# A change to a kernel

A Trainium2 kernel in Tile for eight cores. Each change is traced through the code before it is run; then its result is given, and at the end why.

## The inputs

From the reference program:

~~~python
D_MODEL = 1024
BATCH = 1
SEQ = 512
DEPTH = 1
N_META = 16
CHUNK = 128
PAD = CHUNK - N_META
RET_HEADS = 4
RET_DK = D_MODEL // RET_HEADS
RET_DV = 2 * RET_DK
SB_HEADS = D_MODEL // 64
SB_DH = 64
D_FF = -(-8 * D_MODEL // (3 * 256)) * 256
ROPE_BASE = 10000.0
NORM_EPS = 1e-6
GN_EPS = 1e-5
PROJ_SPLIT = (
    RET_HEADS * RET_DK,
    RET_HEADS * RET_DK,
    RET_HEADS * RET_DV,
    RET_HEADS * RET_DV,
    SB_HEADS * SB_DH,
    SB_HEADS * SB_DH,
    SB_HEADS * SB_DH,
    D_MODEL,
    D_MODEL,
)
PROJ_WIDTH = sum(PROJ_SPLIT)
kernel_name = "hybrid_retention_stickbreaking_block"
_drawn_inputs = setup_float32
def setup_float32(seed: int = 0) -> dict:
    key = jax.random.key(0)
    ks = jax.random.split(key, 12)
    f32 = jnp.float32
    nrm = lambda k, shape, fan: jax.random.normal(k, shape, f32) * (fan ** -0.5)
    gain = lambda k: 1.0 + 0.02 * jax.random.normal(k, (DEPTH, D_MODEL), f32)
    return {
        "x": jax.random.normal(ks[0], (BATCH, SEQ, D_MODEL), f32),
        "meta_tokens": jax.random.normal(ks[1], (N_META, D_MODEL), f32),
        "w_in": nrm(ks[2], (DEPTH, D_MODEL, PROJ_WIDTH), D_MODEL),
        "w_ret_out": nrm(ks[3], (DEPTH, RET_HEADS * RET_DV, D_MODEL), RET_HEADS * RET_DV),
        "w_sb_out": nrm(ks[4], (DEPTH, SB_HEADS * SB_DH, D_MODEL), SB_HEADS * SB_DH),
        "w_out": nrm(ks[5], (DEPTH, D_MODEL, D_MODEL), D_MODEL),
        "w_ffn_in": nrm(ks[6], (DEPTH, D_MODEL, 2 * D_FF), D_MODEL),
        "w_ffn_out": nrm(ks[7], (DEPTH, D_FF, D_MODEL), D_FF),
        "norm_mix_pre": gain(ks[8]),
        "norm_mix_post": gain(ks[9]),
        "norm_ffn_pre": gain(ks[10]),
        "norm_ffn_post": gain(ks[11]),
    }
def setup_float32(seed=0):
    import zlib
    import numpy as np
    out = dict(_drawn_inputs(seed))
    spreads = {}
    factors = {'norm_mix_post': 3.466, 'norm_ffn_pre': 3.518, 'norm_ffn_post': 4.904}
    for name, (base, spread) in spreads.items():
        noise = np.random.default_rng([zlib.crc32(name.encode()), seed]).standard_normal(out[name].shape)
        drawn = base * np.exp(spread * noise) if base else spread * noise
        out[name] = __import__('jax').numpy.asarray(drawn.astype(out[name].dtype))
    for name, factor in factors.items():
        out[name] = (out[name] * factor).astype(out[name].dtype)
    return out
def setup_inputs():
    return {k: jnp.asarray(v).astype(jnp.bfloat16) for k, v in setup_float32(0).items()}
~~~

## The kernel

This version passes the check below. Parts that the changes do not touch are left out, as marked.

~~~python
import numpy as np
import ml_dtypes
from concourse import mybir, bass
AF = mybir.ActivationFunctionType
ALU = mybir.AluOpType
BF = mybir.dt.bfloat16
F32 = mybir.dt.float32
ALL = [list(range(8))]
NEG = -1.0e30
def input_shard_spec():
    return {}
def _tables():
    bf = ml_dtypes.bfloat16
    half = 128
    inv = 10000.0 ** (-np.arange(half, dtype=np.float64) / half)
    pos = np.concatenate([np.arange(512) + 16, np.arange(16)]).astype(np.float64)
    ang = inv[:, None] * pos[None, :]
    rot = np.concatenate([np.cos(ang), np.sin(ang)], axis=1)
    decay = np.zeros((4, 128, 1024))
    s = np.arange(128)[:, None].astype(np.float64)
    t = np.arange(512)[None, :].astype(np.float64)
    for h in range(4):
        lg = np.log1p(-(2.0 ** (-5.0 - h)))
        decay[h, :, :512] = np.where(t >= s, np.exp(lg * np.maximum(t - s, 0)), 0.0) / 16.0
        decay[h, :16, 512:] = np.exp(lg * (16 + t - s[:16])) / 16.0
    i = np.arange(128)
    ident = np.eye(128)
# ... lines 28 to 38 stand in the diff
    rot_np, decay_np, mats_np = _tables()
    rot_d = nc.inline_tensor(rot_np, name="rot_tab")
    decay_d = nc.inline_tensor(decay_np, name="decay_tab")
    mats_d = nc.inline_tensor(mats_np, name="mats_tab")
    pid = nc.sync.partition_id()
    head = pid // 2
    x, meta = ins["x"], ins["meta_tokens"]
# ... lines 46 to 58 stand in the diff
            return ps.tile(list(shape), dt, name="bank", tag="bank")
# ... lines 60 to 69 stand in the diff
        nc.gpsimd.memset(xm[:], 0.0)
        nc.scalar.dma_start(out=xm[0:16, :], in_=meta[:, :])
        nc.scalar.dma_start(out=xm[32:48, :], in_=meta[:, :])
        ident, tri, nones, mask = (mats[:, i, :] for i in range(4))
        trim = mats[:64, 4, 0:64]
        nonem = (mats[:, 4, 64:128], mats[:, 5, 0:64])
        gpre = T([128, 8], BF, "gpre")
        nc.scalar.dma_start(out=gpre[:], in_=ins["norm_mix_pre"][0, :].rearrange("(k p) -> p k", p=128))
        def wload(name, col0, n, mult):
            t = T([128, 8, n], BF, name)
            load(out=t[:], in_=w_in[0, :, bass.ds(mult * n + col0, n)].rearrange("(k p) c -> p k c", p=128))
            return t
        w_sq = wload("w_sq", 6144, 128, pid)
        w_sk = wload("w_sk", 7168, 128, pid)
        w_sv = wload("w_sv", 8192, 128, pid)
        w_rk = wload("w_rk", 1024, 256, head)
        w_rq = wload("w_rq", 0, 256, head)
        rot = T([128, 2, 528], BF, "rot")
        load(out=rot[:], in_=rot_d[:, :].rearrange("p (a t) -> p a t", a=2))
        w_rv = wload("w_rv", 2048, 256, pid)
        dec = T([128, 2, 512], BF, "dec")
        load(out=dec[:], in_=decay_d[bass.ds(head, 1), :, :].rearrange("o p (a t) -> p (o a) t", a=2))
# ... lines 92 to 104 stand in the diff
        load(out=w_so[:], in_=ins["w_sb_out"][0].rearrange("(k p) c -> p k c", p=128))
        w_ro = T([128, 16, 1024], BF, "w_ro")
        for a in range(2):
            load(out=w_ro[:, 8 * a:8 * a + 8, :], in_=ins["w_ret_out"][0, 1024 * a:1024 * a + 1024, :].rearrange("(k p) c -> p k c", p=128))
        w_o = T([128, 8, 1024], BF, "w_o")
        load(out=w_o[:], in_=ins["w_out"][0, :, :].rearrange("(k p) c -> p k c", p=128))
        nhalf = T([128, 8], F32, "nhalf")
        nc.gpsimd.memset(nhalf[:], -0.5)
        hnT = T([128, 8, 560], BF, "hnT")
        junk = T([128, 1024], BF, "junk")
        junk2 = T([128, 1024], BF, "junk2")
        gpf = T([128, 8], F32, "gpf")
        nc.vector.tensor_copy(gpf[:], gpre[:])
        tiny = T([128, 1], F32, "tiny")
        nc.gpsimd.memset(tiny[:], 0.0)
# ... lines 120 to 123 left out
        pairm = T([128, 128], F32, "pairm")
        pts = [P((128, 2, 512), BF) for _ in range(4)]
        ptm = P((128, 8, 48), BF)
        def square(eng, src, p, c):
            if eng == "a":
                nc.scalar.activation(junk[:p], src, AF.Square, accum_out=ssq[:p, c:c + 1])
            else:
                nc.vector.scalar_tensor_tensor(junk2[:p], src, 1.0, src, op0=ALU.mult, op1=ALU.mult, accum_out=ssq[:p, c:c + 1])
        for c in range(4):
            for k in range(8):
                nc.tensor.transpose(pts[k // 2][:, k % 2, 128 * c:128 * c + 128], xs[:, c, 128 * k:128 * k + 128], ident)
        for k in range(8):
            nc.tensor.transpose(ptm[:, k, :], xm[:, 128 * k:128 * k + 128], ident[:48, :48])
        square("a", xs[:, 0, :], 128, 0)
        square("d", xs[:, 1, :], 128, 1)
        square("a", xs[:, 2, :], 128, 2)
        for k in range(8):
            if k % 2 == 0:
                nc.scalar.activation(hnT[:, k, 0:512], pts[k // 2][:, k % 2, :], AF.Copy, scale=gpf[:, k:k + 1])
            else:
                nc.vector.tensor_scalar(hnT[:, k, 0:512], pts[k // 2][:, k % 2, :], gpf[:, k:k + 1], None, op0=ALU.mult)
        square("d", xs[:, 3, :], 128, 3)
        square("a", xm[:], 48, 4)
# ... lines 147 to 152 stand in the diff
        nc.vector.tensor_scalar(ms5[:], ssq[:], 1.0 / 1024, 1e-6, op0=ALU.mult, op1=ALU.add)
        nc.gpsimd.tensor_tensor(rs5[:], ms5[:], nhalf[:, 0:5], op=ALU.pow)
        def projT(w, lo, with_meta=False):
            b = P()
            for k in range(8):
                nc.tensor.matmul(b[:], lhsT=w[:, k, lo:lo + 128], rhs=hnT[:, k, 0:512], start=k == 0, stop=k == 7)
            m = None
            if with_meta:
                m = P((128, 16))
                for k in range(8):
                    nc.tensor.matmul(m[:], lhsT=w[:, k, lo:lo + 128], rhs=hnT[:, k, 512:528], start=k == 0, stop=k == 7)
            return b, m
        def vproj(w, n, mm):
            per = 512 // n
            out = []
            for g in range(4 // per):
                b = P((128, per, n))
                for i in range(per):
                    c = g * per + i
                    for k in range(8):
                        nc.tensor.matmul(b[:, i, :], lhsT=hnT[:, k, 128 * c:128 * c + 128], rhs=w[:, k, :], start=k == 0, stop=k == 7)
                out.append(b)
            m = P((mm, n))
            for k in range(8):
                nc.tensor.matmul(m[:], lhsT=hnT[:, k, 512:512 + mm], rhs=w[:, k, :], start=k == 0, stop=k == 7)
            return out, m
        def pairproj(wa, wb):
            out = []
            for g in range(2):
                b = P((128, 4, 128))
                for i in range(4):
                    t0 = 64 * (4 * g + i)
                    for k in range(8):
                        for a, w in ((0, wa), (1, wb)):
                            nc.tensor.matmul(b[64 * a:64 * a + 64, i, :], lhsT=hnT[:, k, t0:t0 + 64], rhs=w(k), start=k == 0, stop=k == 7)
# ... lines 188 to 202 stand in the diff
        br = P()
        bk, m = projT(w_sk, 0, True)
        for c in range(4):
            nc.tensor.matmul(br[:, 128 * c:128 * c + 128], lhsT=rs5[:, c:c + 1].to_broadcast([128, 128]), rhs=identf[:], start=True, stop=True)
        brm = P((128, 16))
        nc.tensor.matmul(brm[:], lhsT=rs5[:16, 4:5].to_broadcast([16, 128]), rhs=identf[:16, :16], start=True, stop=True)
        nc.scalar.activation(rsb[:], br[:], AF.Copy)
        rsbm = T([128, 16], F32, "rsbm")
        nc.scalar.activation(rsbm[:], brm[:], AF.Copy)
        nc.vector.tensor_tensor(rsq[:], rs5[:], rs5[:], op=ALU.mult)
        sqT = T([128, 512], BF, "sqT")
        nc.vector.scalar_tensor_tensor(sqT[:], bq[:], 0.125, rsb[:], op0=ALU.mult, op1=ALU.mult)
        skT = T([128, 512], BF, "skT")
        nc.vector.tensor_tensor(skT[:], bk[:], rsb[:], op=ALU.mult)
        skm = T([128, 64], BF, "skm")
# ... lines 218 to 227 left out
        def q0(j):
            return max(j - 1, 0) * 128
        def nrow(j):
            return 16 if j == 0 else 128
# ... lines 232 to 234 left out
        spaT = T([128, 14, 512], BF, "spaT")
        sp, aT = spaT[:, 0:7, :], spaT[:, 7:14, :]
        def view(t, h, j, lo, hi):
            i, c = where[h, j]
            return t[:, i, c + lo - q0(j):c + hi - q0(j)]
        def zmm(group, tiles, final):
            todo = [(t, e) for t, i in zip(tiles, group) for e in banks[i]]
            todo.sort(key=lambda te: te[1][2])
            for t, (h, j, lo) in todo:
                n = 512 - q0(j)
                k0 = 128 * (j - 1)
                nc.tensor.matmul(t[:, lo:lo + n], lhsT=skT[64 * h:64 * h + 64, k0:k0 + 128], rhs=sqT[64 * h:64 * h + 64, q0(j):512], start=lo == 0, stop=False)
            for t, (h, j, lo) in todo:
                nc.tensor.matmul(t[:, lo:lo + 128], lhsT=ident, rhs=mask, start=False, stop=final and (lo > 0 or j != 2))
        def soft(group):
            tiles = [P() for _ in group]
            zmm(group, tiles, True)
            for t, i in zip(tiles, group):
                nc.scalar.activation(sp[:, i, 0:wide[i]], t[:, 0:wide[i]], AF.Softplus)
        def zmeta(stop):
# ... lines 255 to 263 stand in the diff
        r3 = T([128, 2, 512], BF, "r3")
        r2 = T([128, 2, 512], BF, "r2")
        r1 = T([128, 2, 512], BF, "r1")
        for h in range(2):
            for dst, j, src in ((r3, 3, None), (r2, 2, r3), (r1, 1, r2)):
                a0, a1 = q0(j), q0(j) + 128
                nc.vector.tensor_copy(dst[:, h, a0:a1], view(sp, h, j, a0, a1))
                other = view(sp, h, 4, 384, 512) if src is None else src[:, h, a1:512]
                nc.vector.tensor_tensor(dst[:, h, a1:512], view(sp, h, j, a1, 512), other, op=ALU.add)
        def attn(group):
            tiles = [P() for _ in group]
            zmm(group, tiles, False)
            for t, i in zip(tiles, group):
                for h, j, lo in banks[i]:
                    n = 512 - q0(j)
                    nc.tensor.matmul(t[:, lo:lo + n], lhsT=tri, rhs=sp[:, i, lo:lo + n], start=False, stop=j == 4)
                    if j < 4:
                        src, t0 = {1: (r2, 128), 2: (r3, 256), 3: (None, 384)}[j]
                        rhs = view(sp, h, 4, 384, 512) if src is None else src[:, h, t0:512]
                        nc.tensor.matmul(t[:, lo + t0 - q0(j):lo + n], lhsT=nones, rhs=rhs, start=False, stop=j != 2)
                nc.scalar.activation(aT[:, i, 0:wide[i]], t[:, 0:wide[i]], AF.Exp)
        def attn_meta():
            t = zmeta(False)
            nc.tensor.matmul(t[:64, :], lhsT=trim, rhs=sp[:64, 6, :], start=False, stop=False)
            for h in range(2):
                nc.tensor.matmul(t[:64, :], lhsT=nonem[h], rhs=r1[:, h, :], start=False, stop=h == 1)
            nc.scalar.activation(aT[:64, 6, :], t[:64, :], AF.Exp)
        kraw = T([128, 2, 528], BF, "kraw")
        qraw = T([128, 2, 512], BF, "qraw")
        def rkp(i):
            b, m = projT(w_rk, 128 * i, True)
            nc.scalar.activation(kraw[:, i, 0:512], b[:], AF.Copy)
            nc.vector.tensor_copy(kraw[:, i, 512:528], m[:])
        def rqp(i):
            b, _ = projT(w_rq, 128 * i)
            nc.scalar.activation(qraw[:, i, :], b[:], AF.Copy)
# ... lines 300 to 339 stand in the diff
        for j in (1, 2, 3, 4):
            for h in range(2):
                nc.tensor.matmul(yb[64 * h:64 * h + 64, q0(j):512], lhsT=sv[:, j, 64 * h:64 * h + 64],
# ... lines 343 to 369 stand in the diff
            bank = P((128, 2, 128))
            for ii in range(2):
# ... lines 372 to 523 stand in the diff
~~~

## The check

Each version is built for the chip and then run in the instruction-level simulator with its race detector on. The run must end, and the outputs must be finite and agree with the reference within bounds. A version can fail by a data race, a semaphore race, a deadlock, NaN or inf, wrong values, a read of memory that it has not written, or a refusal by the build. The simulator fills memory that was never written with NaN and refuses most reads of bytes that still belong to an earlier tile. Tile gives a tile its slot at its first write; tiles of one tag take their slots in the order in which the code first writes them, while other ready work may be reordered; a deadlock over slots is found when the kernel is built.

## Change 1, to the kernel above

~~~diff
--- before.py
+++ after.py
@@ -28,11 +28,12 @@
     tri = -(i[:, None] >= i[None, :]).astype(np.float64)
     ones = -np.ones((128, 128))
     mask = np.where(i[:, None] >= i[None, :], NEG, 0.0)
+    quad = (i[:, None] % 32 == i[None, :] % 32).astype(np.float64)
     pair = (i[:, None] % 64 == i[None, :] % 64).astype(np.float64)
     seg = lambda n: np.concatenate([np.full((n, 16), v) for v in (1, 0, 2, 0)], axis=1)
     trim = np.zeros((128, 64))
     trim[0:16, 0:16] = trim[32:48, 32:48] = tri[:16, :16]
-    mats = np.concatenate([ident, tri, ones, mask, trim, -1.0 * (seg(128) == 1), -1.0 * (seg(128) == 2), np.zeros((128, 64)), pair], axis=1)
+    mats = np.concatenate([ident, tri, ones, mask, trim, -1.0 * (seg(128) == 1), -1.0 * (seg(128) == 2), np.zeros((128, 64)), pair, quad], axis=1)
     return rot.astype(bf), decay.astype(bf), mats.astype(bf)
 def kernel(tc, ins, outs):
     nc = tc.nc
@@ -46,13 +47,13 @@
     w_in = ins["w_in"]
     import contextlib
     with contextlib.ExitStack() as es:
-        es.enter_context(tc.manual_schedule(engines={mybir.EngineType.PE, mybir.EngineType.Activation, mybir.EngineType.DVE, mybir.EngineType.Pool}))
+        es.enter_context(tc.manual_schedule(engines={mybir.EngineType.PE, mybir.EngineType.Activation, mybir.EngineType.DVE, mybir.EngineType.Pool, mybir.EngineType.SP}))
         pool = es.enter_context(tc.sbuf_pool(name="sb", bufs=1))
         ps = es.enter_context(tc.psum_pool(name="ps", bufs=8))
-        tags = {"rn": "w_sq", "th": "w_sq", "u": "w_sk", "sgx": "w_sk", "sgo": "w_sv", "gown": "xm", "qraw": "rsb", "hn2": "ysT", "res": "ysT", "h2T": "skT", "ysnd": "rot", "traw": "dec", "tg": "dec", "aall": "w_rv", "w_fo1": "w_ro", "ms_": "sqT", "mg": "skT", "uT": "graw", "xs": "t0", "h2all": "t0", "w_fo2": "w_so", "hnT": "t3", "rall": "t3",
-                "w_rk": "t4", "w_fa": "t4", "w_rq": "t5", "w_fb": "t5", "r1": "t6", "tha": "t6", "r2": "t7", "sa": "t7",
-                "r3": "t8", "act": "t8", "tmpp1": "junk2", "tmpp3": "junk2", "krc": "tb", "qrc": "tb",
-                "krs": "tc", "qrs": "tc", "kraw": "td", "h1": "td", "zz": "zz"}
+        tags = {"th": "w_sq", "u": "w_sk", "sgx": "w_sk", "sgo": "w_sv", "yc": "w_sq", "kraw": "td", "uT": "graw", "sbr": "ysT",
+                "xs": "t0", "h2allA": "t0", "h2allB": "t4", "w_rk": "t4", "w_rq": "t5", "aallA": "w_rv", "aallB": "w_rg", "w_fo1": "w_ro", "w_fo2": "w_so", "scr2": "hnT", "scr": "t5", "w_f": "spaT", "rallA": "t6", "rallB": "t7",
+                "r1": "t6", "r2": "t7", "actA": "r3", "krc": "tb", "qrc": "tb", "krs": "tc", "qrs": "tc", "ysnd": "rot",
+                "gt": "td", "msT": "sqT"}
         def T(shape, dt, name):
             return pool.tile(shape, dt, name=name, tag=tags.get(name, name))
         def P(shape=(128, 512), dt=F32):
@@ -60,10 +61,10 @@
         load = nc.sync.dma_start
         def after(ld, other):
             tc.add_manual_dep(ld.ins, other.ins.name, mybir.DependencyInfo(mybir.DependencyClass.Sync, mybir.DependencyReason.DATA), reason="load after exchange")
-        mats = T([128, 7, 128], BF, "mats")
+        mats = T([128, 8, 128], BF, "mats")
         xs = T([128, 4, 1024], BF, "xs")
         load(out=xs[:, 0, :], in_=x[0, 0:128, :])
-        nc.scalar.dma_start(out=mats[:], in_=mats_d[:, :].rearrange("p (a b) -> p a b", a=7))
+        nc.scalar.dma_start(out=mats[:], in_=mats_d[:, :].rearrange("p (a b) -> p a b", a=8))
         for c in range(1, 4):
             load(out=xs[:, c, :], in_=x[0, 128 * c:128 * (c + 1), :])
         xm = T([48, 1024], BF, "xm")
@@ -92,13 +93,16 @@
         w_rg = wload("w_rg", 4096, 256, pid)
         w_ga = wload("w_ga", 9216, 128, pid)
         w_gb = wload("w_gb", 10240, 128, pid)
-        xo = T([128, 512], BF, "xo")
-        gmp = T([128, 512], BF, "gmp")
-        gfp = T([128, 512], BF, "gfp")
+        xp = T([128, 512], BF, "xp")
         for h in range(2):
-            load(out=xo[64 * h:64 * h + 64, :], in_=x[0, bass.ds(pid * 64, 64), 512 * h:512 * h + 512])
-            load(out=gmp[64 * h:64 * h + 64, :], in_=ins["norm_mix_post"][0:1, 512 * h:512 * h + 512].to_broadcast([64, 512]))
-            load(out=gfp[64 * h:64 * h + 64, :], in_=ins["norm_ffn_post"][0:1, 512 * h:512 * h + 512].to_broadcast([64, 512]))
+            load(out=xp[64 * h:64 * h + 64, :], in_=x[0, bass.ds(pid * 64, 64), 512 * h:512 * h + 512])
+        xo = T([128, 2, 256], BF, "xo")
+        gmp = T([128, 256], BF, "gmp")
+        gfp = T([128, 256], BF, "gfp")
+        for q in range(4):
+            load(out=xo[32 * q:32 * q + 32, :, :], in_=x[0, bass.ds(pid * 64, 64), 256 * q:256 * q + 256].rearrange("(a t) c -> t a c", a=2))
+            load(out=gmp[32 * q:32 * q + 32, :], in_=ins["norm_mix_post"][0:1, 256 * q:256 * q + 256].to_broadcast([32, 256]))
+            load(out=gfp[32 * q:32 * q + 32, :], in_=ins["norm_ffn_post"][0:1, 256 * q:256 * q + 256].to_broadcast([32, 256]))
         gffn = T([128, 8], BF, "gffn")
         load(out=gffn[:], in_=ins["norm_ffn_pre"][0, :].rearrange("(k p) -> p k", p=128))
         w_so = T([128, 8, 1024], BF, "w_so")
@@ -147,6 +151,8 @@
         nc.vector.tensor_tensor(hnT[:, :, 512:560], ptm[:], gpre[:].unsqueeze(2).to_broadcast([128, 8, 48]), op=ALU.mult)
         nc.gpsimd.tensor_copy(identf[:], ident)
         nc.gpsimd.tensor_copy(pairm[:], mats[:, 6, :])
+        quadm = T([128, 128], F32, "quadm")
+        nc.gpsimd.tensor_copy(quadm[:], mats[:, 7, :])
         ms5 = T([128, 5], F32, "ms5")
         rs5 = T([128, 5], F32, "rs5")
         rsq = T([128, 5], F32, "rsq")
@@ -188,15 +194,15 @@
                 out.append(b)
             return out
         def exchange(cc, n, dst, src, **pattern):
-            i = cc.remote_dma_broadcast_einops(dst[:], src, remote_sem=cc.sems[n], **pattern)
-            cc.wait_inc(cc.sems[n], i, acquire=[dst[:]])
+            i = cc.remote_dma_broadcast_einops(dst, src, remote_sem=cc.sems[n], **pattern)
+            cc.wait_inc(cc.sems[n], i, acquire=[dst])
             return cc.last_trigger
         A2A = dict(rearrange="R p S f -> S p R f")
         ysall = T([128, 8, 64], BF, "ysall")
         gall = T([128, 8, 128], BF, "gall")
         yall = T([128, 8, 66], F32, "yall")
-        tall = T([128, 8, 128], BF, "tall")
-        cm1 = tc.collective(replica_groups=ALL, shared_outs=[ysall[:], gall[:], yall[:], tall[:]], sems=4)
+        tall = T([128, 8, 2, 64], BF, "tall")
+        cm1 = tc.collective(replica_groups=ALL, shared_outs=[ysall[:], gall[:], yall[:], tall[:].rearrange("p r g f -> p r (g f)")], sems=4)
         cc1 = cm1.__enter__()
         bq, _ = projT(w_sq, 0)
         rsb = T([128, 512], F32, "rsb")
@@ -255,9 +261,7 @@
             t = P()
             nc.tensor.matmul(t[:64, :], lhsT=skm[:], rhs=sqT[:], start=True, stop=stop)
             return t
-        soft((0, 1))
-        soft((2, 3))
-        soft((4, 5))
+        soft((0, 1, 2, 3, 4, 5))
         t = zmeta(True)
         nc.scalar.activation(sp[:64, 6, :], t[:64, :], AF.Softplus)
         nc.scalar.activation(tiny[:], tiny[:], AF.Exp)
@@ -300,40 +304,45 @@
         def rotate(raw, n, name):
             tcos = T([128, 2, n], BF, name + "c")
             tsin = T([128, 2, n], BF, name + "s")
-            o = T([128, 2, n], BF, name)
+            o = T([128, 2, 640 if n > 512 else n], BF, name)
+            if n > 512:
+                nc.gpsimd.memset(o[:, :, 528:640], 0.0)
             nc.vector.tensor_tensor(tcos[:], raw[:], rot[:, 0:1, 0:n].to_broadcast([128, 2, n]), op=ALU.mult)
             nc.vector.tensor_tensor(tsin[:], raw[:], rot[:, 1:2, 0:n].to_broadcast([128, 2, n]), op=ALU.mult)
-            nc.vector.tensor_tensor(o[:, 0, :], tcos[:, 0, :], tsin[:, 1, :], op=ALU.subtract)
-            nc.vector.tensor_tensor(o[:, 1, :], tcos[:, 1, :], tsin[:, 0, :], op=ALU.add)
+            nc.vector.tensor_tensor(o[:, 0, 0:n], tcos[:, 0, :], tsin[:, 1, :], op=ALU.subtract)
+            nc.vector.tensor_tensor(o[:, 1, 0:n], tcos[:, 1, :], tsin[:, 0, :], op=ALU.add)
             return o
+        sso, mso, rso, r2o, rho, c4o = (T([128, 1], F32, n) for n in ("sso", "mso", "rso", "r2o", "rho", "c4o"))
+        sq2 = T([128, 2], F32, "sq2")
+        csum = T([128, 2], F32, "csum")
+        nc.vector.scalar_tensor_tensor(junk2[:, 0:512], xp[:], 1.0, xp[:], op0=ALU.mult, op1=ALU.mult, accum_out=sso[:])
+        for a in range(2):
+            nc.vector.scalar_tensor_tensor(junk2[:, 0:256], xo[:, a, :], 1.0, xo[:, a, :], op0=ALU.mult, op1=ALU.mult, accum_out=sq2[:, a:a + 1])
+        def own_norm():
+            bo = P((128, 4))
+            nc.tensor.matmul(bo[:, 0:1], lhsT=pairm[:], rhs=sso[:], start=True, stop=True)
+            nc.tensor.matmul(bo[:, 2:4], lhsT=quadm[:], rhs=sq2[:], start=True, stop=True)
+            nc.vector.tensor_scalar(mso[:], bo[:, 0:1], 1.0 / 1024, 1e-6, op0=ALU.mult, op1=ALU.add)
+            nc.vector.tensor_scalar(csum[:], bo[:, 2:4], 1024e-6, None, op0=ALU.add)
+            nc.gpsimd.tensor_tensor(rso[:], mso[:], nhalf[:, 0:1], op=ALU.pow)
+            nc.vector.tensor_tensor(r2o[:], rso[:], rso[:], op=ALU.mult)
+            nc.vector.tensor_scalar(rho[:], rso[:], 0.5, None, op0=ALU.mult)
+            nc.vector.tensor_scalar(c4o[:], r2o[:], 4.0, None, op0=ALU.mult)
         rkp(0)
         rkp(1)
-        attn((0, 1))
         kr = rotate(kraw, 528, "kr")
+        attn((0, 1, 2, 3))
         rqp(0)
-        attn((2, 3))
-        rqp(1)
         attn((4, 5))
         attn_meta()
+        own_norm()
+        rqp(1)
         qr = rotate(qraw, 512, "qr")
-        sso = T([128, 1], F32, "sso")
-        mso = T([128, 1], F32, "mso")
-        rso = T([128, 1], F32, "rso")
-        r2o = T([128, 1], F32, "r2o")
-        rho = T([128, 1], F32, "rho")
-        c4o = T([128, 1], F32, "c4o")
-        nc.vector.scalar_tensor_tensor(junk2[:, 0:512], xo[:], 1.0, xo[:], op0=ALU.mult, op1=ALU.mult, accum_out=sso[:])
-        bo = P((128, 1))
-        nc.tensor.matmul(bo[:], lhsT=pairm[:], rhs=sso[:], start=True, stop=True)
-        nc.vector.tensor_scalar(mso[:], bo[:], 1.0 / 1024, 1e-6, op0=ALU.mult, op1=ALU.add)
-        nc.gpsimd.tensor_tensor(rso[:], mso[:], nhalf[:, 0:1], op=ALU.pow)
-        nc.vector.tensor_tensor(r2o[:], rso[:], rso[:], op=ALU.mult)
-        nc.vector.tensor_scalar(rho[:], rso[:], 0.5, None, op0=ALU.mult)
-        nc.vector.tensor_scalar(c4o[:], r2o[:], 4.0, None, op0=ALU.mult)
         rv = T([128, 5, 256], BF, "rv")
         bvs, m = vproj(w_rv, 256, 16)
         for g in range(2):
             nc.vector.tensor_copy(rv[:, 1 + 2 * g:3 + 2 * g, :], bvs[g][:])
+        nc.gpsimd.memset(rv[:, 0, :], 0.0)
         nc.vector.tensor_copy(rv[:16, 0, :], m[:])
         yb = P()
         nc.tensor.matmul(yb[:], lhsT=sv[:64, 0, :], rhs=aT[:64, 6, :], start=True, stop=False)
@@ -343,27 +352,24 @@
                                  rhs=view(aT, h, j, q0(j), 512), start=False, stop=j == 4)
         ysT = T([128, 512], BF, "ysT")
         nc.vector.tensor_copy(ysT[:], yb[:])
-        exchange(cc1, 0, ysall, ysT[:].rearrange("p (s f) -> p s f", s=8), **A2A)
+        exchange(cc1, 0, ysall[:], ysT[:].rearrange("p (s f) -> p s f", s=8), **A2A)
         graw = T([128, 8, 128], BF, "graw")
         for g, b in enumerate(pairproj(lambda k: w_rg[:, k, 0:128], lambda k: w_rg[:, k, 128:256])):
             nc.scalar.activation(graw[:, 4 * g:4 * g + 4, :], b[:], AF.Copy)
-        exchange(cc1, 1, gall, graw[:], **A2A)
-        th = T([128, 8, 128], BF, "th")
-        sgx = T([128, 8, 128], BF, "sgx")
-        sgo = T([128, 8, 128], BF, "sgo")
+        exchange(cc1, 1, gall[:], graw[:], **A2A)
         slot = {0: (0, 0), 1: (1, 0), 2: (2, 0), 4: (2, 384), 3: (3, 0)}
         sc = T([128, 4, 512], BF, "sc")
         for bk in range(4):
             bank = P()
             for j in (jj for jj in (0, 1, 2, 4, 3) if slot[jj][0] == bk):
-                lo, n, r = slot[j][1], 512 - q0(j), nrow(j)
+                lo, n = slot[j][1], 512 - q0(j)
                 k0 = 512 if j == 0 else 128 * (j - 1)
                 for i in range(2):
-                    nc.tensor.matmul(bank[:r, lo:lo + n], lhsT=kr[:, i, k0:k0 + r], rhs=qr[:, i, q0(j):512], start=i == 0, stop=i == 1)
+                    nc.tensor.matmul(bank[:, lo:lo + n], lhsT=kr[:, i, k0:k0 + 128], rhs=qr[:, i, q0(j):512], start=i == 0, stop=i == 1)
             for j in (jj for jj in (0, 1, 2, 4, 3) if slot[jj][0] == bk):
-                lo, n, r = slot[j][1], 512 - q0(j), nrow(j)
-                d = dec[:16, 1, :] if j == 0 else dec[:, 0, 0:n]
-                nc.vector.scalar_tensor_tensor(sc[:r, bk, lo:lo + n], bank[:r, lo:lo + n], rsq[:r, (j + 4) % 5:(j + 4) % 5 + 1], d, op0=ALU.mult, op1=ALU.mult)
+                lo, n = slot[j][1], 512 - q0(j)
+                d = dec[:, 1, :] if j == 0 else dec[:, 0, 0:n]
+                nc.vector.scalar_tensor_tensor(sc[:, bk, lo:lo + n], bank[:, lo:lo + n], rsq[:, (j + 4) % 5:(j + 4) % 5 + 1], d, op0=ALU.mult, op1=ALU.mult)
         ysnd = T([128, 8, 66], F32, "ysnd")
         ysv = ysnd[:].rearrange("p s f -> p (s f)").bitcast(BF).rearrange("p (s f) -> p s f", s=8)
         for g in range(4):
@@ -372,152 +378,223 @@
                 b8 = 2 * g + ii
                 last = b8 // 2 + 1
                 for j in range(last + 1):
-                    r = nrow(j)
                     lo = slot[j][1] + 64 * b8 - q0(j)
                     for e in range(2):
-                        nc.tensor.matmul(bank[64 * e:64 * e + 64, ii, :], lhsT=sc[:r, slot[j][0], lo:lo + 64], rhs=rv[:r, j, 128 * e:128 * e + 128], start=j == 0, stop=j == last)
+                        nc.tensor.matmul(bank[64 * e:64 * e + 64, ii, :], lhsT=sc[:, slot[j][0], lo:lo + 64], rhs=rv[:, j, 128 * e:128 * e + 128], start=j == 0, stop=j == last)
             for ii in range(2):
                 b8 = 2 * g + ii
                 st = ysnd[:, b8, 64:66]
                 nc.vector.tensor_scalar(ysv[:, b8, 0:128], bank[:, ii, :], 1.0, 0.0, op0=ALU.mult, op1=ALU.add, accum_out=st[:, 0:1])
                 nc.scalar.activation(junk[:, 0:128], bank[:, ii, :], AF.Square, accum_out=st[:, 1:2])
         yav = yall[:].rearrange("p s f -> p (s f)").bitcast(BF).rearrange("p (s f) -> p s f", s=8)
-        y_sent = exchange(cc1, 2, yall, ysnd[:], **A2A)
-        w_fa = T([128, 8, 352], BF, "w_fa")
-        after(load(out=w_fa[:], in_=ins["w_ffn_in"][0, :, bass.ds(pid * 352, 352)].rearrange("(k p) c -> p k c", p=128)), y_sent)
-        w_fb = T([128, 8, 352], BF, "w_fb")
-        after(load(out=w_fb[:], in_=ins["w_ffn_in"][0, :, bass.ds(pid * 352 + 2816, 352)].rearrange("(k p) c -> p k c", p=128)), y_sent)
+        y_sent = exchange(cc1, 2, yall[:], ysnd[:], **A2A)
+        w_f = T([128, 2, 8, 352], BF, "w_f")
+        w_fa, w_fb = w_f[:, 0], w_f[:, 1]
+        after(load(out=w_fa, in_=ins["w_ffn_in"][0, :, bass.ds(pid * 352, 352)].rearrange("(k p) c -> p k c", p=128)), y_sent)
+        after(load(out=w_fb, in_=ins["w_ffn_in"][0, :, bass.ds(pid * 352 + 2816, 352)].rearrange("(k p) c -> p k c", p=128)), y_sent)
         w_fo = []
         wf = ins["w_ffn_out"][0].rearrange("(r q) c -> q r c", q=352)
+        th = T([128, 8, 128], BF, "th")
+        sgx = T([128, 8, 128], BF, "sgx")
+        sgo = T([128, 8, 128], BF, "sgo")
         nc.scalar.activation(th[:], gall[:], AF.Tanh, scale=rho[:, 0:1])
         nc.vector.tensor_scalar(sgx[:], gall[:], r2o[:, 0:1], None, op0=ALU.mult)
         nc.vector.scalar_tensor_tensor(sgo[:], th[:], 1.0, sgx[:], op0=ALU.add, op1=ALU.mult)
-        traw = T([128, 8, 128], BF, "traw")
-        for g, b in enumerate(pairproj(lambda k: w_ga[:, k, :], lambda k: w_gb[:, k, :])):
-            nc.scalar.activation(traw[:, 4 * g:4 * g + 4, :], b[:], AF.Copy)
-        t_sent = exchange(cc1, 3, tall, traw[:], **A2A)
-        cm1.__exit__(None, None, None)
-        gown = T([128, 2, 4, 128], BF, "gown")
-        load(out=gown[64:128, 0], in_=tall[0:64, 4:8, :])
-        load(out=gown[0:64, 1], in_=tall[64:128, 0:4, :])
-        w_fo.append(T([128, 8, 1024], BF, "w_fo0"))
-        after(load(out=w_fo[0][:], in_=wf[0:128]), t_sent)
+        traw = T([128, 8, 2, 64], BF, "traw")
+        gt = T([128, 512], F32, "gt")
+        bg, _ = projT(w_ga, 0)
+        nc.vector.tensor_tensor(gt[:], bg[:], rsb[:], op=ALU.mult)
+        nc.scalar.activation(traw[:, :, 0, :], gt[:].rearrange("p (s f) -> p s f", s=8), AF.Tanh, scale=0.5)
         bst = P((128, 4, 2))
-        stv = yall[:, :, 64:66]
+        stv = yall[:, :, 64:66].rearrange("p (h q) f -> p q h f", q=2)
         for q in range(2):
-            nc.tensor.matmul(bst[:], lhsT=pairm[:], rhs=stv.rearrange("p (h q) f -> p q h f", q=2)[:, q], start=q == 0, stop=q == 1)
+            nc.tensor.matmul(bst[:], lhsT=pairm[:], rhs=stv[:, q], start=q == 0, stop=q == 1)
         mv = T([128, 4, 2], F32, "mv")
         m2 = T([128, 4], F32, "m2")
         var = T([128, 4], F32, "var")
         v4 = T([128, 4], F32, "v4")
         rs4 = T([128, 4], F32, "rs4")
+        yc = T([128, 8, 128], BF, "yc")
+        u = T([128, 8, 128], BF, "u")
         nc.vector.tensor_scalar(mv[:], bst[:], 1.0 / 512, None, op0=ALU.mult)
-        nc.vector.tensor_tensor(m2[:], mv[:, :, 0], mv[:, :, 0], op=ALU.mult)
-        nc.vector.tensor_tensor(var[:], mv[:, :, 1], m2[:], op=ALU.subtract)
-        nc.vector.tensor_scalar(var[:], var[:], 0.0, None, op0=ALU.max)
-        nc.vector.tensor_scalar(v4[:], var[:], c4o[:, 0:1], 4e-5, op0=ALU.mult, op1=ALU.add)
+        nc.vector.scalar_tensor_tensor(m2[:], mv[:, :, 0], c4o[:, 0:1], mv[:, :, 0], op0=ALU.mult, op1=ALU.mult)
+        nc.vector.scalar_tensor_tensor(var[:], mv[:, :, 1], c4o[:, 0:1], m2[:], op0=ALU.mult, op1=ALU.subtract)
+        nc.vector.tensor_scalar(v4[:], var[:], 0.0, 4e-5, op0=ALU.max, op1=ALU.add)
         nc.gpsimd.tensor_tensor(rs4[:], v4[:], nhalf[:, 0:4], op=ALU.pow)
-        nc.gpsimd.tensor_copy(gown[0:64, 0], tall[0:64, 0:4, :])
-        nc.gpsimd.tensor_copy(gown[64:128, 1], tall[64:128, 4:8, :])
-        h2all = T([128, 8, 8, 64], BF, "h2all")
-        aall = T([128, 8, 3, 64], BF, "aall")
-        rall = T([128, 8, 512], BF, "rall")
-        cm2 = tc.collective(replica_groups=ALL, shared_outs=[h2all[:], aall[:], rall[:]], sems=3)
-        cc2 = cm2.__enter__()
+        bgb, _ = projT(w_gb, 0)
+        for h in range(4):
+            nc.vector.scalar_tensor_tensor(yc[:, 2 * h:2 * h + 2, :], yav[:, 2 * h:2 * h + 2, 0:128], mv[:, h, 0:1], sgo[:, 2 * h:2 * h + 2, :], op0=ALU.subtract, op1=ALU.mult)
         bs = P()
         for r in range(8):
             for h in range(2):
                 nc.tensor.matmul(bs[64 * h:64 * h + 64, :], lhsT=ysall[:, r, :], rhs=w_so[:, r, 512 * h:512 * h + 512], start=r == 0, stop=r == 7)
-        rn = T([128, 8, 128], BF, "rn")
-        u = T([128, 8, 128], BF, "u")
+        for h in range(2):
+            nc.vector.tensor_scalar(u[:, 2 * h:2 * h + 2, :], yc[:, 2 * h:2 * h + 2, :], rs4[:, h:h + 1], None, op0=ALU.mult)
+            nc.scalar.activation(u[:, 2 * h + 4:2 * h + 6, :], yc[:, 2 * h + 4:2 * h + 6, :], AF.Copy, scale=rs4[:, h + 2:h + 3])
+        nc.vector.tensor_tensor(gt[:], bgb[:], rsb[:], op=ALU.mult)
+        nc.scalar.activation(traw[:, :, 1, :], gt[:].rearrange("p (s f) -> p s f", s=8), AF.Tanh, scale=0.5)
+        t_sent = exchange(cc1, 3, tall[:].rearrange("p r g f -> p r (g f)"), traw[:].rearrange("p s g f -> p s (g f)"), **A2A)
+        cm1.__exit__(None, None, None)
+        h2all, aall, rall = [], [], []
+        for n in "AB":
+            h2all.append(T([128, 8, 8, 32], BF, "h2all" + n))
+            aall.append(T([128, 8, 3, 32], BF, "aall" + n))
+            rall.append(T([128, 8, 256], BF, "rall" + n))
+        cm2 = tc.collective(replica_groups=ALL, shared_outs=[t[:] for t in h2all + aall + rall], sems=6)
+        cc2 = cm2.__enter__()
+        w_fo.append(T([128, 8, 1024], BF, "w_fo0"))
+        after(load(out=w_fo[0][:], in_=wf[0:128]), t_sent)
         pt = P((128, 8, 128), BF)
         uT = T([128, 8, 128], BF, "uT")
-        for h in range(4):
-            nc.vector.tensor_scalar(rn[:, 2 * h:2 * h + 2, :], yav[:, 2 * h:2 * h + 2, 0:128], mv[:, h, 0:1], rs4[:, h:h + 1], op0=ALU.subtract, op1=ALU.mult)
-            nc.vector.tensor_tensor(u[:, 2 * h:2 * h + 2, :], rn[:, 2 * h:2 * h + 2, :], sgo[:, 2 * h:2 * h + 2, :], op=ALU.mult)
-            for r in (2 * h, 2 * h + 1):
-                nc.tensor.transpose(pt[:, r, :], u[:, r, :], ident)
-            if h == 1:
-                nc.scalar.activation(uT[:, 0:4, :], pt[:, 0:4, :], AF.Copy)
-        nc.vector.tensor_copy(uT[:, 4:8, :], pt[:, 4:8, :])
-        tg = T([128, 2, 512], BF, "tg")
-        nc.scalar.activation(tg[:], gown[:].rearrange("p a r f -> p a (r f)"), AF.Tanh, scale=rho[:, 0:1])
-        ms_ = T([128, 512], BF, "ms_")
-        nc.vector.scalar_tensor_tensor(ms_[:], tg[:, 1, :], 1.0, bs[:], op0=ALU.add, op1=ALU.mult)
-        br = P()
-        for k in range(16):
-            for h in range(2):
-                nc.tensor.matmul(br[64 * h:64 * h + 64, :], lhsT=uT[:, k // 2, 64 * (k % 2):64 * (k % 2) + 64], rhs=w_ro[:, k, 512 * h:512 * h + 512], start=k == 0, stop=k == 15)
-        mr_ = T([128, 512], BF, "mr_")
-        mg = T([128, 512], BF, "mg")
-        nc.vector.scalar_tensor_tensor(mr_[:], tg[:, 0, :], 1.0, br[:], op0=ALU.add, op1=ALU.mult)
-        nc.vector.tensor_tensor(mg[:], mr_[:], ms_[:], op=ALU.add)
-        pt = P((128, 4, 128), BF)
+        for r in range(8):
+            nc.tensor.transpose(pt[:, r, :], u[:, r, :], ident)
+        nc.vector.tensor_copy(uT[:, 0:4, :], pt[:, 0:4, :])
+        nc.scalar.activation(uT[:, 4:8, :], pt[:, 4:8, :], AF.Copy)
+        sbr = T([128, 512], BF, "sbr")
+        nc.scalar.activation(sbr[:], bs[:], AF.Copy)
+        pts_ = P((128, 4, 128), BF)
+        msT = T([128, 8, 64], BF, "msT")
         for j in range(4):
-            nc.tensor.transpose(pt[:, j, :], mg[:, 128 * j:128 * j + 128], ident)
-        mT = T([128, 4, 128], BF, "mT")
-        nc.vector.tensor_copy(mT[:], pt[:])
-        def pair_rstd(src, eps, tag):
-            ss = T([128, 1], F32, "ss" + tag)
-            ms = T([128, 1], F32, "mm" + tag)
-            rs = T([128, 1], F32, "rs" + tag)
-            nc.scalar.activation(junk[:, :512], src, AF.Square, accum_out=ss[:])
-            b = P((128, 1))
-            nc.tensor.matmul(b[:], lhsT=pairm[:], rhs=ss[:], start=True, stop=True)
-            nc.vector.tensor_scalar(ms[:], b[:], 1.0 / 1024, eps, op0=ALU.mult, op1=ALU.add)
-            nc.gpsimd.tensor_tensor(rs[:], ms[:], nhalf[:, 0:1], op=ALU.pow)
-            return rs
-        def post(src, g, resid, out, tag):
-            tmp = T([128, 512], F32, "tmp" + tag)
-            rs = pair_rstd(src, 4e-6, tag)
-            nc.vector.scalar_tensor_tensor(tmp[:], src, rs[:, 0:1], g, op0=ALU.mult, op1=ALU.mult)
-            nc.vector.tensor_tensor(out, tmp[:], resid, op=ALU.add)
-        bm = P()
-        for r in range(8):
-            for h in range(2):
-                nc.tensor.matmul(bm[64 * h:64 * h + 64, :], lhsT=mT[:, r % 4, 64 * (r // 4):64 * (r // 4) + 64], rhs=w_o[:, r, 512 * h:512 * h + 512], start=r == 0, stop=r == 7)
-        h1 = T([128, 512], F32, "h1")
-        post(bm[:], gmp[:], xo[:], h1[:], "p1")
-        rs2 = pair_rstd(h1[:], 1e-6, "p2")
-        hn2 = T([128, 512], BF, "hn2")
-        nc.vector.tensor_scalar(hn2[:], h1[:], rs2[:, 0:1], None, op0=ALU.mult)
-        pt = P((128, 4, 128), BF)
-        for j in range(4):
-            nc.tensor.transpose(pt[:, j, :], hn2[:, 128 * j:128 * j + 128], ident)
-        h2T = T([128, 2, 4, 64], BF, "h2T")
-        nc.vector.tensor_tensor(h2T[:].rearrange("p h j t -> p j h t"), pt[:].rearrange("p j (h t) -> p j h t", h=2),
-                                gffn[:].rearrange("p (h j) -> p j h", h=2).unsqueeze(3).to_broadcast([128, 4, 2, 64]), op=ALU.mult)
-        h2_sent = exchange(cc2, 0, h2all, h2T[:].rearrange("p h j t -> p (h j) t"), repeat="R p k f -> S p R k f")
+            nc.tensor.transpose(pts_[:, j, :], sbr[:, 128 * j:128 * j + 128], ident)
+        for h in range(2):
+            nc.vector.scalar_tensor_tensor(msT[:, 4 * h:4 * h + 4, :], tall[:, 4 * h:4 * h + 4, 1, :], 1.0, pts_[:, :, 64 * h:64 * h + 64], op0=ALU.add, op1=ALU.mult)
+        scr = T([128, 8, 256], BF, "scr")
+        scr2 = T([128, 16, 256], BF, "scr2")
+        def ro_part(b, a, ks):
+            for k in ks:
+                for q in range(4):
+                    nc.tensor.matmul(b[32 * q:32 * q + 32, :], lhsT=uT[:, k // 2, 64 * (k % 2) + 32 * a:64 * (k % 2) + 32 * a + 32],
+                                     rhs=w_ro[:, k, 256 * q:256 * q + 256], start=k == 0, stop=k == 15, tile_position=(0, 32 * q))
+        def merge(b, a, n):
+            rb = scr[:, a, :]
+            nc.scalar.activation(rb, b[:], AF.Copy)
+            pt = P((128, 2, 128), BF)
+            for j in range(2):
+                nc.tensor.transpose(pt[:, j, :], rb[:, 128 * j:128 * j + 128], ident)
+            mr = scr[:, 2 + a, :].rearrange("p (k t) -> p k t", t=32)
+            mT = scr[:, 4 + a, :].rearrange("p (k t) -> p k t", t=32)
+            for j in range(2):
+                nc.vector.scalar_tensor_tensor(mr.rearrange("p (q j) t -> p j q t", j=2)[:, j], tall[:, :, 0, 32 * a:32 * a + 32].rearrange("p (q j) t -> p j q t", j=2)[:, j], 1.0,
+                                               pt[:, j, :].rearrange("p (q t) -> p q t", q=4), op0=ALU.add, op1=ALU.mult)
+            nc.vector.tensor_tensor(mT, mr, msT[:, :, 32 * a:32 * a + 32], op=ALU.add)
+            return mT
+        def wo(mT):
+            b = P((128, 256))
+            for k in range(8):
+                for q in range(4):
+                    nc.tensor.matmul(b[32 * q:32 * q + 32, :], lhsT=mT[:, k, :], rhs=w_o[:, k, 256 * q:256 * q + 256], start=k == 0, stop=k == 7, tile_position=(0, 32 * q))
+            return b
+        class Half:
+            def __init__(self, a):
+                self.a, self.n = a, "AB"[a]
+                self.st = T([128, 3], F32, "st" + self.n)
+                self.tmp = T([128, 256], F32, "tmp" + self.n)
+                self.h1 = T([128, 256], F32, "h1" + self.n)
+                self.sm = [T([128, 1], F32, f"sm{i}{self.n}") for i in range(7)]
+            def sums(self, b):
+                nc.scalar.activation(junk[:, 0:256], b[:], AF.Square, accum_out=self.st[:, 0:1])
+                nc.vector.tensor_tensor(self.tmp[:], b[:], gmp[:], op=ALU.mult)
+                nc.scalar.activation(junk[:, 256:512], self.tmp[:], AF.Square, accum_out=self.st[:, 1:2])
+                nc.vector.scalar_tensor_tensor(junk2[:, 0:256], self.tmp[:], 2.0, xo[:, self.a, :], op0=ALU.mult, op1=ALU.mult, accum_out=self.st[:, 2:3])
+            def quad(self):
+                self.q = P((128, 3))
+                nc.tensor.matmul(self.q[:], lhsT=quadm[:], rhs=self.st[:], start=True, stop=True)
+            def rstd(self):
+                nc.vector.tensor_scalar(self.sm[0][:], self.q[:, 0:1], 1.0 / 1024, 4e-6, op0=ALU.mult, op1=ALU.add)
+                nc.gpsimd.tensor_tensor(self.sm[1][:], self.sm[0][:], nhalf[:, 0:1], op=ALU.pow)
+            def second(self):
+                rs = self.sm[1][:, 0:1]
+                nc.vector.tensor_copy(self.sm[6][:], self.q[:, 2:3])
+                nc.vector.scalar_tensor_tensor(self.sm[2][:], self.q[:, 1:2], rs, self.sm[6][:], op0=ALU.mult, op1=ALU.add)
+                nc.vector.scalar_tensor_tensor(self.sm[3][:], self.sm[2][:], rs, csum[:, self.a:self.a + 1], op0=ALU.mult, op1=ALU.add)
+                nc.vector.tensor_scalar(self.sm[4][:], self.sm[3][:], 1.0 / 1024, 1e-6, op0=ALU.mult, op1=ALU.max)
+                nc.gpsimd.tensor_tensor(self.sm[5][:], self.sm[4][:], nhalf[:, 0:1], op=ALU.pow)
+                nc.vector.scalar_tensor_tensor(self.h1[:], self.tmp[:], rs, xo[:, self.a, :], op0=ALU.mult, op1=ALU.add)
+            def normed(self):
+                self.hn = scr[:, 6 + self.a, :]
+                nc.vector.tensor_scalar(self.hn, self.h1[:], self.sm[5][:, 0:1], None, op0=ALU.mult)
+            def spread(self):
+                pt = P((128, 2, 128), BF)
+                for j in range(2):
+                    nc.tensor.transpose(pt[:, j, :], self.hn[:, 128 * j:128 * j + 128], ident)
+                h2T = scr2[:, self.a, :].rearrange("p (k t) -> p k t", t=32)
+                for j in range(2):
+                    nc.vector.tensor_tensor(h2T.rearrange("p (q j) t -> p j q t", j=2)[:, j], pt[:, j, :].rearrange("p (q t) -> p q t", q=4),
+                                            gffn[:].rearrange("p (q j) -> p j q", j=2)[:, j].unsqueeze(2).to_broadcast([128, 4, 32]), op=ALU.mult)
+                return exchange(cc2, self.a, h2all[self.a][:], h2T, repeat="R p k f -> S p R k f")
+            def ffn(self, b3):
+                if b3 == 0:
+                    self.act = T([128, 3, 256], BF, "act" + self.n)
+                    self.tha, self.sa = scr2[:, 4 + 3 * self.a:7 + 3 * self.a, :], scr2[:, 10 + 3 * self.a:13 + 3 * self.a, :]
+                    nc.gpsimd.memset(self.act[96:128, 2, :], 0.0)
+                n = 128 if b3 < 2 else 96
+                b = P((128, 2, 256))
+                for i, w in enumerate((w_fa, w_fb)):
+                    for k in range(8):
+                        nc.tensor.matmul(b[:n, i, :], lhsT=w[:, k, 128 * b3:128 * b3 + n], rhs=h2all[self.a][:, :, k, :], start=k == 0, stop=k == 7)
+                nc.scalar.activation(self.tha[:n, b3, :], b[:n, 0, :], AF.Tanh, scale=0.5)
+                nc.vector.scalar_tensor_tensor(self.sa[:n, b3, :], self.tha[:n, b3, :], 1.0, b[:n, 0, :], op0=ALU.add, op1=ALU.mult)
+                nc.vector.tensor_tensor(self.act[:n, b3, :], self.sa[:n, b3, :], b[:n, 1, :], op=ALU.mult)
+                if b3 == 2:
+                    exchange(cc2, 2 + self.a, aall[self.a][:], self.act[:].rearrange("p b (s f) -> p b s f", s=8), rearrange="R p b S f -> S p R b f")
+            def ffn_out(self):
+                self.fo = P((128, 256))
+                for b3 in range(3):
+                    n = 128 if b3 < 2 else 96
+                    for r in range(8):
+                        for q in range(4):
+                            nc.tensor.matmul(self.fo[32 * q:32 * q + 32, :], lhsT=aall[self.a][:n, r, b3, :], rhs=w_fo[b3][:n, r, 256 * q:256 * q + 256],
+                                             start=r == 0 and b3 == 0, stop=r == 7 and b3 == 2, tile_position=(0, 32 * q))
+            def last_sums(self):
+                nc.scalar.activation(junk[:, 0:256], self.fo[:], AF.Square, accum_out=self.st[:, 0:1])
+                nc.vector.tensor_tensor(self.tmp[:], self.fo[:], gfp[:], op=ALU.mult)
+            def last(self):
+                self.q = P((128, 1))
+                nc.tensor.matmul(self.q[:], lhsT=quadm[:], rhs=self.st[:, 0:1], start=True, stop=True)
+                self.rstd()
+                res = scr2[:, 2 + self.a, :]
+                nc.vector.scalar_tensor_tensor(res, self.tmp[:], self.sm[1][:, 0:1], self.h1[:], op0=ALU.mult, op1=ALU.add)
+                exchange(cc2, 4 + self.a, rall[self.a][:], res, repeat="R p f -> S p R f")
+            def store(self):
+                ov = outs[0][0].rearrange("(r a t) (q c) -> a q t r c", a=2, t=32, q=4)[self.a]
+                for q in range(4):
+                    (nc.sync if q % 2 == 0 else nc.scalar).dma_start(out=ov[q], in_=rall[self.a][32 * q:32 * q + 32, :, :])
+        A, B = Half(0), Half(1)
+        bA = P((128, 256))
+        bB = P((128, 256))
+        ro_part(bA, 0, range(16))
+        ro_part(bB, 1, range(8))
+        mA = merge(bA, 0, "A")
+        ro_part(bB, 1, range(8, 16))
+        wA = wo(mA)
+        mB = merge(bB, 1, "B")
+        A.sums(wA)
+        wB = wo(mB)
+        A.quad()
+        A.rstd()
+        B.sums(wB)
+        A.second()
+        B.quad()
+        B.rstd()
+        A.normed()
+        hA = A.spread()
         w_fo.append(T([128, 8, 1024], BF, "w_fo1"))
-        after(load(out=w_fo[1][:], in_=wf[128:256]), h2_sent)
+        after(load(out=w_fo[1][:], in_=wf[128:256]), hA)
+        B.second()
+        B.normed()
+        hB = B.spread()
         w_fo.append(T([128, 8, 1024], BF, "w_fo2"))
-        after(load(out=w_fo[2][:96], in_=wf[256:352]), h2_sent)
-        act = T([128, 3, 512], BF, "act")
-        tha = T([128, 3, 512], BF, "tha")
-        sa = T([128, 3, 512], BF, "sa")
-        nc.gpsimd.memset(act[96:128, 2, :], 0.0)
+        after(load(out=w_fo[2][:96], in_=wf[256:352]), hB)
         for b3 in range(3):
-            n = 128 if b3 < 2 else 96
-            ba = P()
-            bb = P()
-            for w, b in ((w_fa, ba), (w_fb, bb)):
-                for k in range(8):
-                    nc.tensor.matmul(b[:n, :], lhsT=w[:, k, 128 * b3:128 * b3 + n], rhs=h2all[:, :, k, :], start=k == 0, stop=k == 7)
-            nc.scalar.activation(tha[:n, b3, :], ba[:n, :], AF.Tanh, scale=0.5)
-            nc.vector.scalar_tensor_tensor(sa[:n, b3, :], tha[:n, b3, :], 1.0, ba[:n, :], op0=ALU.add, op1=ALU.mult)
-            nc.vector.tensor_tensor(act[:n, b3, :], sa[:n, b3, :], bb[:n, :], op=ALU.mult)
-        exchange(cc2, 1, aall, act[:].rearrange("p b (s f) -> p b s f", s=8), rearrange="R p b S f -> S p R b f")
-        bf_ = P()
+            A.ffn(b3)
         for b3 in range(3):
-            n = 128 if b3 < 2 else 96
-            for r in range(8):
-                for h in range(2):
-                    nc.tensor.matmul(bf_[64 * h:64 * h + 64, :], lhsT=aall[:n, r, b3, :], rhs=w_fo[b3][:n, r, 512 * h:512 * h + 512],
-                                     start=r == 0 and b3 == 0, stop=r == 7 and b3 == 2)
-        res = T([128, 512], BF, "res")
-        post(bf_[:], gfp[:], h1[:], res[:], "p3")
-        exchange(cc2, 2, rall, res[:], repeat="R p f -> S p R f")
+            B.ffn(b3)
+        A.ffn_out()
+        A.last_sums()
+        A.last()
+        B.ffn_out()
+        A.store()
+        B.last_sums()
+        B.last()
         cm2.__exit__(None, None, None)
-        ov = outs[0][0].rearrange("(r t) (h c) -> h t r c", t=64, h=2)
-        for h in range(2):
-            (nc.sync if h == 0 else nc.scalar).dma_start(out=ov[h], in_=rall[64 * h:64 * h + 64, :, :])
+        B.store()
~~~

### Trace

1. Hunks in order.
   - `_tables`: `quad` is appended to `mats`.
   - `manual_schedule` gains SP, and the tag map is rewritten.
   - `mats` has 8 blocks.
   - `xp` is new; `xo`, `gmp` and `gfp` become quarter-row layouts.
   - `quadm` is added.
   - `exchange` takes APs, and `tall` is [128,8,2,64].
   - `soft` takes six banks at once.
   - `rotate` pads kr to 640. `own_norm` is new. `rv` block 0 is zeroed. Scores use all 128 rows.
   - Gates are projected transposed. Group norm is reassociated.
   - The tail becomes two 32-token halves with six cc2 semaphores.

2. Table width. ident, tri, ones and mask give 512 columns. trim, two seg blocks and zeros give 4·64=256. pair and quad give 256. The sum is 1024 = 8·128, so `a=8` fits; `mats[:, 6, :]` is still pair and `mats[:, 7, :]` is quad.

3. Tag reuse, with one slot each.
   - w_sq: w_sq, then th, then yc. th is last read by the `sgo` line, and yc is written after it.
   - w_sk: w_sk, sgx, u. sgx is also last read by `sgo`.
   - td: kraw, then gt; kraw is last read in `rotate(kraw...)`.
   - spaT: w_f needs 2·8·352·2=11264 B of 14336 and is loaded after the `yb` matmuls in the code.
   - hnT: scr2 8192 of 8960; the last hnT reader is `projT(w_gb, 0)`, before the first `h2T`.
   - t5: w_rq, scr. t4: w_rk, h2allB. t6 and t7: r1 and r2, then rallA and rallB. r3: actA.
   - qraw no longer takes rsb's slot, which matters because `gt` now reads `rsb[:]` late. Each old tile's readers precede the new first write.

4. Is SBUF full? Bytes per partition:
   - w_sq, w_sk, w_sv, mats 8192; t0 8192; xm 2048; t4 and t5 8192; rot 2112; w_rv 4096; dec 2048; w_rg 4096; w_ga and w_gb 4096; xp, xo, gmp, gfp 3072. Running sum 46144.
   - w_so 16384, w_ro 32768, w_o 16384, w_fo0 16384, hnT 8960, junk and junk2 4096, three fp32 squares 1536, giving 142656.
   - ysall, gall, yall, tall 7232; rsb, sqT, skT 4096; spaT 14336; r3 2048; t6 and t7 8192; td 2112; qraw 2048; tb and tc 4224, giving 186944.
   - kr 2560, qr 2048, rv 2560, sv 1280 if it is 5·128 bf16; ysT, graw, sc 7168; traw 2048; tmp and h1 4096; actB 1536, giving 210240.
   - Small tiles at 32 B each, with skm and rsbm, are about 1408: 211648.

   The Trainium skill (SBUF page) leaves about 208 KiB, 212992. About 1.3 KB remains. The lines that create ssq, identf and sv are left out, so this is close but shows no overflow.

5. PSUM slots. `soft` holds six banks, then zmeta one; the earlier banks bq, bk, br and brm are read before it. `attn((0, 1, 2, 3))` holds four. Around the merge: bst is freed at `mv`, bgb at `gt`, bs at `sbr`; pt, pts_, bA, bB, merge's pt and wA stay under eight. Every release lies earlier in program order than the write that needs it, so no slot cycle forms.

6. Padded scores. For j=0, `kr[:, i, 512:640]`: 528:640 is zeroed by the `memset`, 512:528 is written by the two `0:n` ops with n=528. Rows 16–127 of the bank are 0. `rsq` column 4 below row 48 comes from ssq rows that `square("a", xm[:], 48, 4)` does not write; ssq's initialisation is in left-out lines, but `tensor_scalar(ms5[:], ssq[:]...)` already reads all rows. With zero there, rs is 1000 and rsq 1e6, and 0·1e6·0 is 0. `dec[:, 1, :]` rows 16+ are zeros in the table. `rv[:, 0, :]` is zeroed before rows 0–15 are copied, a tracked overlap. The products are finite and zero.

7. Transposed gates. `projT(w_ga, 0)` gives 128 own channels by 512 tokens; times rsb, tanh at 0.5. That equals the old scale `rho` = 0.5·rso. After the exchange, `tall[p, r, g, f]` is channel 128r+p, own token f. msT: bs row 64h+t, column 512h+128j+p transposes to k=4h+j, and `tall[:, 4 * h:4 * h + 4, 1, :]` matches.

8. Group norm. m2 = c4·m², var = c4·E−m2, then max 0 and +4e-5: c4 is positive, so this is the old value. u = (y−m)·sgo·rs4 is the same product.

9. Quarter tiles. `ro_part` at a=1, k=9, q=3: lhsT is `uT[:, 4, 96:128]`, output rows 96–127, `tile_position=(0, 96)`. The output start agrees with the column tile. `start` occurs once per quadrant; the PSUM page makes the zero region bank × written quadrants, so the four groups in one bank do not clear each other. Between bB's two halves PE writes only other banks. These are column tiles of the same full row span, not row tiles, so that collision does not arise. merge: transposed block j, column 32q+t is channel block k=2q+j, and both rearranges use `(q j)`.

10. ACT and DVE on one bank: `uT[:, 0:4, :]` by DVE against `uT[:, 4:8, :]` by ACT from pt, and `sums` reading b on both. Reads of one bank by two engines collide on hardware, but these are accesses to one tensor's bank by two engines, and Tile orders such pairs itself.

11. Half arithmetic. Σh1² = rs²Σtmp² + rs·Σ2·tmp·xo + Σxo². sm2 = q1·rs + q2, sm3 = sm2·rs + csum, with csum carrying 1024e-6. All three come from `quadm`, which sums rows equal mod 32: the four quarters of one token. sm6 copies q2 to SBUF, so only one PSUM tensor input remains. `last` reuses sm0 and sm1 and tmp after h1 is complete.

12. FFN. h2all[a][:, :, k, :] is 8·32=256 columns; b is [128,2,256] fp32, 2048 B, one bank. tha and sa slices: A 4–6 and 10–12, B 7–9 and 13–15; h2T 0–1, res 2–3: no overlap within 16. `act[96:128, 2, :]` is zeroed before the send. The n=96 contraction reads rows 0–95 of `w_fo[2][:96]`, all loaded.

13. Exchanges. cc2 semaphores: `self.a` 0,1; `2 + self.a` 2,3; `4 + self.a` 4,5, each used once, sems=6. Every core issues A then B, and no A send depends on a remote B send, so there is no cross-core cycle. SP order is w_f, w_fo0, w_fo1 (after hA), w_fo2 (after hB), A.store, B.store; each waits only for earlier work. `A.store()` precedes `cm2.__exit__`, but its rallA read follows the `wait_inc` with `acquire=[dst]`, the same form that lets h2all be read.

14. Output. `"(r a t) (q c) -> a q t r c"` at [a][q] is 32×8×256, matching `rall[a][32q:32q+32]`. Token 64r+32a+t agrees with xo's `(a t)` split. 

15. Weighing. No fault was found. The remaining risks are the roughly 1.3 KB SBUF margin with some tiles unseen, and SP's fixed order. The riskiest new access is the read of rallA inside the open collective, closed by `cc.wait_inc(cc.sems[n], i, acquire=[dst])`. The forecast is a pass.

Verdict before the run: it passes the check (chance of passing: 77 in 100).

### Result

The version passed the check.

## Why change 1 passed

A near version deadlocked:

~~~text
concourse.bass_interp.DeadlockException: Deadlock detected!
Tile gt_851 (needed by I-861, InstTensorTensor from kernel.py::406) is waiting for a slot of tag 'junk2' of pool 'sb' (bufs=1); all of that tag's slots are held by junk2_170.
If the tiles on a line above must be live at the same time, raise bufs= for their tag or give some of them another tag.
~~~

From that version to this one:

~~~diff
--- before.py
+++ after.py
@@ -54,5 +54,5 @@
                 "xs": "t0", "h2allA": "t0", "h2allB": "t4", "w_rk": "t4", "w_rq": "t5", "aallA": "w_rv", "aallB": "w_rg", "w_fo1": "w_ro", "w_fo2": "w_so", "scr2": "hnT", "scr": "t5", "w_f": "spaT", "rallA": "t6", "rallB": "t7",
                 "r1": "t6", "r2": "t7", "actA": "r3", "krc": "tb", "qrc": "tb", "krs": "tc", "qrs": "tc", "ysnd": "rot",
-                "gt": "junk2", "msT": "sqT"}
+                "gt": "td", "msT": "sqT"}
         def T(shape, dt, name):
             return pool.tile(shape, dt, name=name, tag=tags.get(name, name))
@@ -505,5 +505,6 @@
             def second(self):
                 rs = self.sm[1][:, 0:1]
-                nc.vector.scalar_tensor_tensor(self.sm[2][:], self.q[:, 1:2], rs, self.q[:, 2:3], op0=ALU.mult, op1=ALU.add)
+                nc.vector.tensor_copy(self.sm[6][:], self.q[:, 2:3])
+                nc.vector.scalar_tensor_tensor(self.sm[2][:], self.q[:, 1:2], rs, self.sm[6][:], op0=ALU.mult, op1=ALU.add)
                 nc.vector.scalar_tensor_tensor(self.sm[3][:], self.sm[2][:], rs, csum[:, self.a:self.a + 1], op0=ALU.mult, op1=ALU.add)
                 nc.vector.tensor_scalar(self.sm[4][:], self.sm[3][:], 1.0 / 1024, 1e-6, op0=ALU.mult, op1=ALU.max)
~~~

The place most easily broken is `gt`, a new tile in a one-slot pool (`bufs=1`). It takes its slot at its first write, `nc.vector.tensor_tensor(gt[:], bg[:], rsb[:], op=ALU.mult)`, and gets it only when the old tile's last access is done.

Here `"gt": "td"` follows `kraw`. Its last reads are the two products in `kr = rotate(kraw, 528, "kr")`, well before `bg, _ = projT(w_ga, 0)`. Sizes fit: `kraw` is 2·528·2 = 2112 bytes, `gt` 512·4 = 2048.

The near version had `"gt": "junk2"`. `junk2` is written again much later, in `sums`: `nc.vector.scalar_tensor_tensor(junk2[:, 0:256], ...)`, for A and for B. So `junk2_170` stays live past `gt_851`. The message names this pair; I-861, an `InstTensorTensor`, is by its type and by the first-write rule the `gt` multiply quoted first. That multiply waits for `junk2` to be released. The release waits for `sums`, which stands later in DVE's written order (DVE is in `manual_schedule`) and, through `traw`, the exchange of `tall` and `merge`, also needs `gt`. Swapping the tag removes the cycle. The other hunk does not touch that tag: the `sm[6]` copy only leaves one PSUM tensor input in that line of `second`.

The slot at first write comes from the stated check. That a slot is released only after every accessor is how Tile works, and the message, with `junk2_170` still holding the slot, fits it. The accessors come from the code.

On a chip. No chip run of this version is shown, and a pass in the simulator leaves that open.

The trace in hindsight. Step 3 decided it: "kraw is last read in `rotate(kraw...)`" closes the slot that the near version got wrong. Step 15 nevertheless named rallA, not `gt`, as riskiest.

False, step 13: "no A send depends on a remote B send". `A.ffn_out()` stands after the three `B.ffn(b3)` calls on PE, whose queue keeps matmul order, and those read `h2all[1]`, filled by the peers' B sends; so A's send on semaphore 4 does depend on them. No cycle results, since the peers' B spreads precede all of this on every core.

The byte total recounts to 211648, leaving about 1,200. It assumed sv, ssq and identf, whose lines are left out; the pass settles that the build found space. Step 6 also assumed ssq's initial zeros.

To carry over. When a change gives a new tile the tag of an existing one in a `bufs=1` pool, find the old tile's last access anywhere in the code, helper methods called later included; it must not depend on the new tile's first write, nor stand behind it on an engine in `manual_schedule`.
